# A change to a kernel

A Trainium2 kernel in raw Bass. Each change is traced through the code before it is run; then its result is given, and at the end why.

## The inputs

From the reference program:

~~~python
D_MODEL = 1024
BATCH = 1
SEQ = 256
DEPTH = 2
N_HEADS = 16
HEAD_DIM = D_MODEL // N_HEADS
MOBA_BLOCK = 256
MOBA_TOPK = 3
Q_CHUNK = 32
ROPE_THETA = 10000.0
RWKV_HEAD = 64
RWKV_HEADS = D_MODEL // RWKV_HEAD
DECAY_LORA = 64
AAA_LORA = 64
GATE_LORA = 128
LNX_EPS = 64e-5
D_FF = ((8 * D_MODEL // 3 + 127) // 128) * 128
CONV_WIDTH = 3
N_MIXERS = 2
N_ATTN_LAYERS = (DEPTH + N_MIXERS - 1) // N_MIXERS
N_RWKV_LAYERS = DEPTH // N_MIXERS
RMS_EPS = 1e-6
_first_inputs = first_inputs
_narrow_inputs = first_inputs
CHUNK = 64
Q_BLOCK = 128
MEM_LEN = 256
ROPE_THETA_2 = 500000.0
LN_EPS = 1e-5
DEEPNORM_ALPHA = (2.0 * DEPTH) ** 0.25
DEEPNORM_BETA = (8.0 * DEPTH) ** -0.25
DIFF_HEADS = 8
DIFF_HEAD_DIM = 64
DIFF_ROPE_DIM = DIFF_HEAD_DIM // 4
MLA_HEADS = 8
MLA_Q_RANK = 256
MLA_KV_RANK = 256
MLA_ROPE_DIM = 32
MLA_NOPE_DIM = 96
MLA_V_DIM = 128
IDX_HEADS = 16
IDX_DIM = 64
IDX_ROPE_DIM = IDX_DIM // 4
IDX_TOPK_MAX = 256
MEM_HEADS = 4
N_GROUPS = 4
EXPERTS_PER_GROUP = 4
def setup_inputs(seed=0):
    out = dict(first_inputs(seed))
    for name, value in second_inputs(seed + 1).items():
        if name != "x":
            out[name + "_2"] = value
    return out
def setup_inputs(seed=0):
    import zlib
    import numpy as np
    out = dict(_drawn_inputs(seed))
    spreads = {}
    factors = {'a_lambda_2': 8.0,
     'a_subln_g_2': 8.0,
     'b_q_norm_g_2': 8.0,
     'b_kv_norm_g_2': 8.0,
     'moe_b_group_2': 8.0,
     'moe_b_expert_2': 8.0}
    for name, (base, spread) in spreads.items():
        noise = np.random.default_rng([zlib.crc32(name.encode()), seed]).standard_normal(out[name].shape)
        drawn = base * np.exp(spread * noise) if base else spread * noise
        out[name] = jnp.asarray(drawn.astype(out[name].dtype))
    for name, factor in factors.items():
        out[name] = (out[name] * factor).astype(out[name].dtype)
    return out
~~~

## The kernel

This version passes the check below. Parts that the changes do not touch are left out, as marked.

~~~python
import math
from collections import namedtuple
from contextlib import ExitStack, contextmanager
import numpy as np
import concourse.bass as bass
from concourse import mybir
F32 = mybir.dt.float32
F32R = mybir.dt.float32r
I32 = mybir.dt.int32
ALU = mybir.AluOpType
ACT = mybir.ActivationFunctionType
AX = mybir.AxisListType.X
P = 128
SEQ = 256
D = 1024
T = SEQ // P
KD = D // P
COLS = 512
F_FF = ((8 * D // 3 + 127) // 128) * 128
FT = F_FF // P
FU = FT // 2
N_EXPERTS, N_GROUPS, PER_GROUP, EXPERT_FF = 16, 4, 4, 512
EU = N_EXPERTS * EXPERT_FF // (2 * P)
EPG = 4
SLOTS_E = 64
# ... lines 26 to 42 left out
ROUTE = N_GROUPS + N_EXPERTS
BLK = 2048
# ... lines 45 to 54 left out
Norm = namedtuple("Norm", "kind gain bias src first")
class Signal:
    def __init__(self, sem):
        self.sem, self.base, self.count = sem, 0, 0
    def up(self, step=1, runs=1):
        self.count += step * runs
        return self.sem
    def at(self, n):
        return self.base + n
def build_program(nc, d, out):
    with ExitStack() as ctx:
        def sb(name, shape, dt=F32):
            return ctx.enter_context(nc.sbuf_tensor(name, shape, dt))
        ring = sb("ring", [P, SLOTS, UNIT])
        h = sb("h", [P, T, D])
        xT = sb("xT", [P, KD, SEQ])
# ... lines 71 to 77 left out
        stat = sb("stat", [P, 128])
        overflow = sb("overflow", [P, 1], I32)
# ... lines 80 to 101 left out
        def bank(b):
            return ps[:, b, :]
        def blk(i):
            return span(i, i + 1)
        def fill(pe, n, b=7):
            wide = ident[:].rearrange("p (o f) -> p o f", o=1).broadcast_to([P, 2, P])
            for _ in range(n):
                pe.matmul(bank(b)[:, 0:2 * P].rearrange("p (o f) -> p o f", o=2), ident[:], wide, start=True, stop=True, skip_group_check=True)
# ... lines 110 to 113 left out
        def col(name, i, n=1):
            return cols[:, COL[name] + i:COL[name] + i + n]
        signals = {}
        def sig(name):
            if name not in signals:
                signals[name] = Signal(ctx.enter_context(nc.semaphore(name)))
            return signals[name]
# ... lines 121 to 124 left out
        def link(eng, name, ins, step=1):
# ... lines 126 to 181 left out
        unscaled = []
# ... lines 183 to 186 left out
            link(dve, "dve_step", dve.scalar_tensor_tensor(x, x, scale, product, ALU.mult, ALU.add))
# ... lines 188 to 200 left out
        ms, std, rstd, shift, warm = stat[:, 2:4], stat[:, 4:6], stat[:, 6:8], stat[:, 36:38], stat[:, 38:39]
# ... lines 202 to 217 left out
                link(dve, "dve_step", dve.tensor_tensor(ms, mean, mean, ALU.mult))
# ... lines 219 to 221 left out
        def norm_dve(dve, norm):
            root, inv_ready, ready = sig("row_root"), sig("inverse_ready"), sig("normed_dve")
            mean_squares(dve, norm.kind, norm.first)
            dve.wait_ge(root.sem, root.at(1))
            if norm.kind == "ln":
                link(dve, "dve_step", dve.reciprocal(rstd, std))
                dve.scalar_tensor_tensor(shift, mean, -1.0, rstd, ALU.mult, ALU.mult).then_inc(inv_ready.up(), 1)
            else:
                dve.reciprocal(rstd, std).then_inc(inv_ready.up(), 1)
                dve.wait_ge(inv_ready.sem, inv_ready.at(1))
            for c in row_halves():
                if norm.kind == "ln":
                    ins = dve.tensor_scalar(h[:, 0, c], h[:, 0, c], mean[:, 0:1], rstd[:, 0:1], ALU.subtract, ALU.mult)
                else:
                    ins = dve.tensor_scalar(norm.src[:, 0, c], h[:, 0, c], rstd[:, 0:1], None, ALU.mult)
                ins.then_inc(ready.up(), 1)
        def norm_act(act, norm):
            ms_ready, root, inv_ready, ready = sig("mean_square"), sig("row_root"), sig("inverse_ready"), sig("normed_act")
            act.wait_ge(ms_ready.sem, ms_ready.at(1))
            act.activation(std, ms, ACT.Sqrt).then_inc(root.up(), 1)
            act.wait_ge(inv_ready.sem, inv_ready.at(1))
            for c in row_halves():
                if norm.kind == "ln":
                    ins = act.activation(h[:, 1, c], h[:, 1, c], ACT.Identity, bias=shift[:, 1:2], scale=rstd[:, 1:2])
                else:
                    ins = act.activation(norm.src[:, 1, c], h[:, 1, c], ACT.Copy, scale=rstd[:, 1:2])
                ins.then_inc(ready.up(), 1)
        def norm_pe(pe, norm, place, after):
            ready, tp = [sig("normed_dve"), sig("normed_act")], sig("transposed")
            for f in range(2):
                for t in range(T):
                    pe.wait_ge(ready[t].sem, ready[t].at(f + 1))
                    for k in range(4 * f, 4 * f + 4):
                        ins = pe.transpose(place(k)[:, t * P:(t + 1) * P], norm.src[:, t, k * P:(k + 1) * P], ident[:])
                        if t == T - 1 and k in after:
                            ins.then_inc(tp.up(after[k]), after[k])
# ... lines 258 to 262 left out
        def norm_x_act(act, norm, xs, k):
            tp, made, high, split = sig("transposed"), sig("x_made"), sig("x_high"), sig("x_split")
# ... lines 265 to 276 left out
        def norm_x_dve(dve, norm, xs, k):
            high, split = sig("x_high"), sig("x_split")
# ... lines 279 to 284 left out
        def split_norm(kind, gain, bias=None, z=None, first=False):
# ... lines 286 to 288 left out
        def norm(kind, gain, bias=None, z=None):
            norm = Norm(kind, gain, bias, z if kind == "rms" else h, False)
            def place(k):
                return bank(k // 2)[:, (k % 2) * SEQ:(k % 2 + 1) * SEQ]
            with new_block() as block:
                tp = sig("transposed")
                @block.scalar
                def _(act):
                    norm_act(act, norm)
                    for k in (0, 1, 4, 5):
                        act.wait_ge(tp.sem, tp.at((k | 1) + 1))
                        if bias is None:
                            act.activation(xT[:, k, :], place(k), ACT.Copy, scale=gain[:, k:k + 1])
                        else:
                            act.activation(xT[:, k, :], place(k), ACT.Identity, bias=bias[:, k:k + 1], scale=gain[:, k:k + 1])
                @block.vector
                def _(dve):
                    norm_dve(dve, norm)
                    for k in (2, 3, 6, 7):
                        dve.wait_ge(tp.sem, tp.at((k | 1) + 1))
                        if bias is None:
                            dve.tensor_scalar(xT[:, k, :], place(k), gain[:, k:k + 1], None, ALU.mult)
                        else:
                            dve.tensor_scalar(xT[:, k, :], place(k), gain[:, k:k + 1], bias[:, k:k + 1], ALU.mult, ALU.add)
                @block.tensor
                def _(pe):
                    fill(pe, 3)
                    norm_pe(pe, norm, place, {1: 2, 3: 2, 5: 2, 7: 2})
                    fill(pe, 4)
            if kind != "rms":
                unscaled.append(bias is not None)
        def norm_out(store):
            with new_block() as block:
                ms_ready, root, inv_ready, rows_in, done = sig("mean_square"), sig("row_root"), sig("inverse_ready"), sig("rows_loaded"), sig("rows_done")
# ... lines 323 to 349 left out
        def transpose_all(pairs, scale=None):
            with new_block() as block:
                tp, free = sig("transposed"), [sig("act_evacuated"), sig("dve_evacuated")]
# ... lines 353 to 389 left out
            link(dve, "dve_step", dve.tensor_tensor(b[:, :, half:rot], v[:, :, 0:half], wide(sin[:, half:rot]), ALU.mult))
# ... lines 391 to 401 left out
        def split_operands(bufs, width):
            close_part()
            with ExitStack() as space:
                opened[0] += 1
                yield [[space.enter_context(nc.sbuf_tensor(f"{name}_{x}{opened[0]}", shape, F32R))[:] for x in "hl"]
# ... lines 407 to 410 left out
        def split_projection(block, j0, units, src, xs, ws, act_evac, dve_evac, act_first=None, act_between=None, dve_between=None, norm=None):
            x_high, x_split, high, split, used = (sig(x) for x in ("x_high", "x_split", "weights_high", "weights_split", "chunk_used"))
# ... lines 413 to 576 left out
        def attention(maps, q, k, v, dv, o, scale, masked, work, diff=False):
# ... lines 578 to 646 left out
                                link(dve, "dve_step", dve.tensor_scalar(rs[:, b, :], rs[:, b, :], nlam[:], None, ALU.mult))
# ... lines 648 to 703 left out
            def step(ins):
                link(dve, "dve_step", ins)
# ... lines 706 to 739 left out
        def ffn_stage(n_units, layer, norm, row_src=(), ahead=()):
# ... lines 741 to 744 left out
            with ExitStack() as space:
                def parts_of(name, shape):
                    return [space.enter_context(nc.sbuf_tensor(f"{name}_{x}{layer}", shape, F32R))[:] for x in "hl"]
# ... lines 748 to 753 left out
                number = {x: q for q, x in enumerate(order)}
# ... lines 755 to 762 left out
                with new_block() as block:
                    x_ready, high, split, used = (sig(x) for x in ("x_split", "weights_high", "weights_split", "chunk_used"))
# ... lines 765 to 769 left out
                    def _(pe):
# ... lines 771 to 776 left out
                        for u, c in order:
                            pe.wait_ge(split.sem, split.at(number[u, c] + 1))
                            w = [chunk(part, u, c) for part in range(2)]
                            if c < 4:
                                if c == 0 and u >= 2:
                                    pe.wait_ge(hid_ready.sem, hid_ready.at(u - 1))
                                for k in range(KD):
                                    if number[u, c] == 0:
                                        pe.wait_ge(x_ready.sem, x_ready.at(k + 1))
                                    mm = three(pe, bank(2 * (u % 2) + c // 2)[:, (c % 2) * SEQ:(c % 2 + 1) * SEQ], [x[:, k, :] for x in w], [x[:, k, :] for x in xs],
                                               k == 0, k == KD - 1)
                            elif u < n_units - 1:
                                pe.wait_ge(hid_ready.sem, hid_ready.at(u + 1))
                                for t in range(T):
                                    for n in range(2):
                                        mm = quarter(u, c, t, n)
# ... lines 793 to 796 left out
                        for t in range(T):
                            for n in range(2):
                                for c in (4, 5):
                                    mm = quarter(n_units - 1, c, t, n)
# ... lines 801 to 803 left out
                    def _(act):
# ... lines 805 to 817 left out
                        for u in range(n_units + 1):
# ... lines 819 to 822 left out
                            if u < n_units:
# ... lines 824 to 830 left out
                                for f in range(2):
                                    ft = 2 * u + f
                                    act.activation(conv[:, b, f, :], g[:, f, :], ACT.Identity, bias=col("conv_b", layer * FT + ft),
                                                   scale=col("conv_w", (layer * 3 + 2) * FT + ft)).then_inc(biased.up(), 1)
# ... lines 835 to 901 left out
        def rwkv():
# ... lines 903 to 920 left out
            with new_block() as block:
                mix_ready, mm, evac = sig("mix_ready"), sig("product_ready"), sig("act_evacuated")
# ... lines 923 to 925 left out
                    link(dve, "dve_step", dve.tensor_tensor(xx[:, :, 1:SEQ], xT[:, :, 0:SEQ - 1], xT[:, :, 1:SEQ], ALU.subtract))
                    link(dve, "dve_step", dve.tensor_scalar(xx[:, :, 0:1], xT[:, :, 0:1], -1.0, None, ALU.mult))
# ... lines 928 to 1014 left out
            with new_block() as block:
# ... lines 1016 to 1028 left out
                def _(dve):
                    def step(ins):
                        link(dve, "dve_step", ins)
                    for m in range(KD):
                        dve.tensor_scalar(kk[:, m, :], kx[:, m, :], col("k_k", m), None, ALU.mult).then_inc(kk_raw.up(), 1)
# ... lines 1034 to 1049 left out
                    dve.tensor_tensor(sgm, cum, sgm, ALU.subtract).then_inc(diff_ready.up(), 1)
# ... lines 1051 to 1068 left out
                def _(act):
# ... lines 1070 to 1072 left out
                    act.activation(root, bank(0)[0:HEADS, 0:SEQ], ACT.Sqrt).then_inc(nrm.up(), 1)
                    act.wait_ge(rk_ready.sem, rk_ready.at(1))
                    act.wait_ge(cum_ready.sem, cum_ready.at(1))
                    act.activation(scratch, cum, ACT.Exp, scale=DECAY).then_inc(exp_ready.up(), 1)
                    act.wait_ge(diff_ready.sem, diff_ready.at(1))
                    act.wait_ge(exp_ready.sem, exp_ready.at(1))
                    act.activation(cum, cum, ACT.Exp, scale=-DECAY).then_inc(exp_ready.up(), 1)
                    act.activation(sgm, sgm, ACT.Exp, scale=DECAY).then_inc(exp_ready.up(), 1)
# ... lines 1081 to 1105 left out
            X = [spare[:, 4096 + i * 512:4608 + i * 512].rearrange("p (m s) -> p m s", m=KD) for i in range(2)]
# ... lines 1107 to 1132 left out
            with new_block() as block:
# ... lines 1134 to 1138 left out
                def wait(eng, name, count):
                    eng.wait_ge(n[name].sem, n[name].at(count))
                @block.sync
                def _(sp):
                    sp.dma_start(rows[:, 0, :], d["lnx_w"].rearrange("(o f) -> o f", o=1).broadcast_to([P, D])).then_inc(c_in.up(16), 16)
                    sp.dma_start(rows[:, 1, :], d["lnx_b"].rearrange("(o f) -> o f", o=1).broadcast_to([P, D])).then_inc(c_in.up(16), 16)
# ... lines 1145 to 1251 left out
                def _(act):
# ... lines 1253 to 1270 left out
                    for c in range(NCH):
# ... lines 1272 to 1296 left out
                        act.activation(stat[64:128, 32:48], stat[64:128, 16:32], ACT.Sqrt).then_inc(sig("row_root").up(), 1)
# ... lines 1298 to 1301 left out
                def _(dve):
                    def step(ins):
                        link(dve, "dve_step", ins)
# ... lines 1305 to 1331 left out
                    def gate(c):
                        wait(dve, "z_turned", c + 1)
                        dve.tensor_tensor(xT[:, :, c * CHUNK:(c + 1) * CHUNK], by_pair(bank(M_BANK)), gT[:, :, c * CHUNK:(c + 1) * CHUNK], ALU.mult).then_inc(n["z_gated"].up(), 1)
                    dve.wait_ge(masks_in.sem, masks_in.count)
# ... lines 1336 to 1340 left out
                    for c in range(NCH):
# ... lines 1342 to 1356 left out
                        dve.tensor_tensor(rows3(Y), rows3(Y), by_head(sm), ALU.subtract).then_inc(sig("centred").up(), 1)
# ... lines 1358 to 1363 left out
                        dve.tensor_scalar(stat[64:128, 16:32], sm, 1.0 / HD, LNX_EPS, ALU.mult, ALU.add).then_inc(sig("mean_square").up(), 1)
# ... lines 1365 to 1383 left out
        def ln_cols(i):
            return col("ln_g", i * KD, KD), col("ln_b", i * KD, KD)
# ... lines 1386 to 1389 left out
        def differential():
# ... lines 1391 to 1399 left out
            with new_block() as block:
# ... lines 1401 to 1403 left out
                def _(pe):
                    fill(pe, 14)
                @block.scalar
                def _(act):
                    act.activation(blk(2), blk(5), ACT.Square).then_inc(sq.up(), 1)
                    act.wait_ge(ms.sem, ms.at(1))
                    act.activation(stat[:, 16:32], stat[:, 0:16], ACT.Sqrt).then_inc(root.up(), 1)
                @block.vector
                def _(dve):
                    dve.wait_ge(sq.sem, sq.at(1))
                    link(dve, "dve_step", dve.tensor_reduce(stat[:, 0:16], blk(2).rearrange("p (a f) -> p a f", f=P), AX, ALU.add))
                    dve.tensor_scalar(stat[:, 0:16], stat[:, 0:16], 1.0 / P, LN_EPS, ALU.mult, ALU.add).then_inc(ms.up(), 1)
                    link(dve, "dve_step", dve.tensor_scalar(stat[:, 48:49], col("subln", 0), 1.0 - LAMBDA_INIT, None, ALU.mult))
                    dve.wait_ge(root.sem, root.at(1))
                    link(dve, "dve_step", dve.reciprocal(stat[:, 32:48], stat[:, 16:32]))
                    link(dve, "dve_step", dve.tensor_tensor(o3, o3, stat[:, 32:48].rearrange("p (a o) -> p a o", o=1).broadcast_to([P, 16, P]), ALU.mult))
            transpose_all([(o, xT)], scale=stat[:, 48:49])
            project(2, residual=ALPHA, row_src=(d["ln_g"][0], d["ln_b"][0]))
        def cross_attention(layer):
            project_features(xT, fm(2), norm=split_norm("ln", *ln_cols(3 * layer)))
            o = tok(3)
            attention(4, lambda m, t: [fm(2)[:, 2 * m + i, t * P:(t + 1) * P] for i in range(2)], lambda m: [memK[:, 2 * m + i, :] for i in range(2)],
                      lambda m, kt: memV[:, kt, m * 256:(m + 1) * 256], 256, lambda m, t: o[:, t, m * 256:(m + 1) * 256],
# ... lines 1427 to 1436 stand in the diff
            w = space.enter_context(nc.sbuf_tensor(f"routing{layer}", [P, BLK], F32))[:]
            put, *parts_h = [space.enter_context(nc.sbuf_tensor(f"{x}{layer}", [P, BLK], F32R))[:] for x in ("places", "token_h", "token_l")]
            parts_h = [x.rearrange("p (t f) -> p t f", t=T) for x in parts_h]
            lg, key = w[:, 0:40].rearrange("p (t n) -> p t n", t=T), w[:, 40:48].rearrange("p (t n) -> p t n", t=T)
            gsel, es = w[:, 48:56].rearrange("p (t n) -> p t n", t=T), w[:, 56:64].rearrange("p (t n) -> p t n", t=T)
# ... lines 1442 to 1447 left out
            comb = stat[:, 64:96].rearrange("p (t g e) -> p t g e", t=T, g=4)
            bias, rank = w[:, 192:212], w[:, 212:216]
            sel, place = w[:, 224:256].rearrange("p (t g e) -> p t g e", t=T, g=4), w[:, 256:288]
            tri, ones, slot_no = w[:, 512:512 + P], w[:, 640:640 + P], w[:, 768:768 + SLOTS_E]
            hids = w[:, 1024:1152].rearrange("p (f s) -> p f s", f=2)
            put_w = blk(2)
# ... lines 1454 to 1457 left out
            QUAD = 4 * SLOTS_E
            UQ = EU // N_GROUPS
            QUARTERS = [(t, c) for t in range(T) for c in range(2)]
            rowsE = span(4, 6).rearrange("p (e s) -> p e s", e=N_EXPERTS)
            hid = blk(3)[:, 0:1024].rearrange("p (b f s) -> p b f s", b=2, f=2)
            act_out = blk(3)[:, 1024:2048].rearrange("p (b f s) -> p b f s", b=2, f=2)
# ... lines 1464 to 1469 stand in the diff
                return n // UQ + 1 < N_GROUPS and n % UQ in (1, 2, 5, 6)
            def aside(n):
                return sum(sw_at(m) or gather_at(m) for m in range(n + 1))
# ... lines 1473 to 1479 stand in the diff
                first_out, x_act, x_dve, put_weighted, aside_done, aside_out, silu_done, hid_made, hid_turned, hid_ready, y_copied = (sig(f"{x}{layer}") for x in (
                    "first_gathered", "first_copied_act", "first_copied_dve", "places_weighted", "aside_done", "aside_copied", "silu_done",
                    "expert_hidden_made", "hidden_turned", "hidden_copied", "outputs_copied"))
                def runs(eng, body):
                    for u in range(EPG):
# ... lines 1485 to 1492 left out
                def at(i, u):
                    return i * EPG + u
                def either(eng, dense, sparse):
                    eng.wait_ge(known.sem, known.at(1))
                    counts = {s: s.count for s in signals.values()}
                    full = eng.value_load(overflow[0:1, 0:1], min_val=0, max_val=1)
                    with eng.If(full == 0):
                        sparse()
                    for s, n in counts.items():
                        s.count = n
                    with eng.Else():
                        dense()
                def scale(dve):
                    unscaled[:] = scale_bias
                    scale_rows(dve)
                    dve.tensor_copy(stat[:, 40:41], stat[:, 36:37]).then_inc(scaled.up(), 1)
                def load_rows(act):
                    act.wait_ge(scaled.sem, scaled.at(1))
                    for n, r in enumerate(row_src):
                        act.dma_start(rows[:, n, :], r.rearrange("(o f) -> o f", o=1).broadcast_to([P, D])).then_inc(rows_in.up(16), 16)
                def gate_up_weights(j):
                    return ring[:, j % SLOTS, 0:DOWN_AT].rearrange("p (g k n) -> p g k n", g=2, k=KD)
                def down_weights(j):
# ... lines 1516 to 1527 stand in the diff
                    n = N_EXPERTS
                    pe.matmul(bank(1)[:, 0:n], tri, s0, start=True, stop=True)
                    for o, a in ((n, tri), (2 * n, ones)):
# ... lines 1531 to 1537 stand in the diff
                            for f in range(2):
                                for k in range(4):
                                    last = pe.transpose(bank(2 * t + f)[:, k * P:(k + 1) * P], h[:, t, (4 * f + k) * P:(4 * f + k + 1) * P], ident[:])
                        last.then_inc(turned.up(), 1)
                        pe.wait_ge(x_made.sem, x_made.at(1))
                        for e in range(N_EXPERTS):
                            if e >= 8 and e % 2 == 0:
                                pe.wait_ge(weights_in.sem, weights_in.at(e // 2 - 3))
                            for t in range(T):
                                c = comb[:, t, e // 4, e % 4:e % 4 + 1].broadcast_to([P, P])
# ... lines 1548 to 1581 left out
                    def sparse():
# ... lines 1583 to 1589 left out
                        def gate_up(n):
# ... lines 1591 to 1594 left out
                            for k in range(KD):
                                if n == 0 and k % 2 == 0:
                                    copied = (x_act, x_dve)[k // 2 % 2]
                                    pe.wait_ge(copied.sem, copied.at(k // 4 + 1))
# ... lines 1599 to 1602 left out
                        def scatter(e, done=None):
                            pe.wait_ge(aside_out.sem, aside_out.at(aside(e // 2 * 4)))
                            pe.wait_ge(y_copied.sem, y_copied.at(e + 1))
                            for t, c in QUARTERS:
# ... lines 1607 to 1609 left out
                                if done is not None:
                                    last.then_inc(done.up(), 1)
                        def down(n):
# ... lines 1613 to 1615 left out
                            for f in range(2):
                                for c in range(2):
                                    last = pe.matmul(bank(2)[c * SLOTS_E:(c + 1) * SLOTS_E, :], hids[:, f, :], wd[:, f, c * 512:(c + 1) * 512],
                                                     start=(n % 2 == 0 and f == 0), stop=(n % 2 == 1 and f == 1), skip_group_check=True)
                            last.then_inc(dn.up(), 1)
                        def work_aside(n):
# ... lines 1622 to 1626 left out
                            if sw_at(n):
                                e0 = 4 * q + u // 2
                                pe.wait_ge(put_weighted.sem, put_weighted.at(1 if q == 0 else 2))
                                for e in (e0, e0 + 1):
                                    for t in range(T):
                                        at = ((e - e0) * T + t) * P
                                        for c in range(2):
                                            last = pe.matmul(bank(3)[c * SLOTS_E:(c + 1) * SLOTS_E, at:at + P], put_w[:, t * D + e * SLOTS_E:t * D + (e + 1) * SLOTS_E], ident[:],
                                                             start=True, stop=True, skip_group_check=True)
                            else:
                                pe.wait_ge(placed.sem, placed.at(2))
                                k0 = {1: 0, 2: 2, 5: 4, 6: 6}[u]
                                for k in (k0, k0 + 1):
                                    last = gather(3, q + 1, k, k - k0)
                            last.then_inc(aside_done.up(), 1)
                        def turn(n):
                            pe.wait_ge(hid_made.sem, hid_made.at(n + 1))
                            up = slice(SLOTS_E, 2 * SLOTS_E)
# ... lines 1645 to 1651 stand in the diff
                            last = gather(4 + k // 2, 0, k, k % 2)
                            if k % 2:
# ... lines 1654 to 1662 left out
                        down(EU - 1)
                        scatter(N_EXPERTS - 1, summed)
# ... lines 1665 to 1671 stand in the diff
                    act.wait_ge(e_in.sem, e_in.at(2))
                    act.activation(de, dm, ACT.Exp).then_inc(e_out.up(), 1)
                    act.activation(stat[:, 41:42], ident[:, 0:1], ACT.Silu)
                    def dense():
                        act.wait_ge(turned.sem, turned.at(1))
                        for t in range(T):
                            for f in range(2):
                                ins = act.copy(xT[:, 4 * f:4 * f + 4, t * P:(t + 1) * P], bank(2 * t + f).rearrange("p (k s) -> p k s", k=4))
# ... lines 1680 to 1691 left out
                    def sparse():
                        def input_rows(b, q, k, at):
                            return act.activation(xs[q % 2][:, k, :], bank(b)[:, at * QUAD:(at + 1) * QUAD], ACT.Identity, bias=shift[:, k:k + 1], scale=gain[:, k:k + 1])
# ... lines 1695 to 1699 left out
                        for n in range(EU):
                            q, u = n // UQ, n % UQ
                            act.wait_ge(gu.sem, gu.at(n + 1))
                            act.activation(sg[SLOTS_E:2 * SLOTS_E, :], bank(0)[0:SLOTS_E, 0:2 * P], ACT.Silu).then_inc(silu_done.up(), 1)
# ... lines 1704 to 1722 left out
                def _(dve):
                    def step(ins):
                        link(dve, "dve_step", ins)
                    def w4(x):
                        return x.rearrange("p (t o) -> p t o", o=1).broadcast_to([P, T, 4])
                    wr = rank.rearrange("p (o n) -> p o n", o=1).broadcast_to([P, T, 4])
                    def first_max(x, m, onehot):
                        step(dve.tensor_reduce(m, x, AX, ALU.max))
                        step(dve.tensor_tensor(key, x, w4(m), ALU.is_equal))
# ... lines 1732 to 1743 stand in the diff
                        el = lg[:, t, 4:ROUTE].rearrange("p (g e) -> p e g", g=4)
                        ins = dve.tensor_tensor(eg[:, t], el, gsel[:, t:t + 1, :].broadcast_to([P, 4, 4]), ALU.mult)
                    step(ins)
                    step(dve.tensor_reduce(es, eg, AX, ALU.add))
                    first_max(es, m1, oh1)
                    step(dve.scalar_tensor_tensor(es2, oh1, MASKED, es, ALU.mult, ALU.add))
                    first_max(es2, m2, oh2)
                    dve.tensor_tensor(dm, m2, m1, ALU.subtract).then_inc(e_in.up(), 1)
                    step(dve.tensor_tensor(tmp, oh1, oh2, ALU.add))
                    for t in range(T):
# ... lines 1754 to 1759 stand in the diff
                    step(dve.tensor_tensor(den, den, gsum, ALU.mult))
                    step(dve.reciprocal(w1, den))
# ... lines 1762 to 1764 left out
                    step(dve.tensor_tensor(tmp, oh1, oh2, ALU.add))
                    for t in range(T):
# ... lines 1767 to 1783 stand in the diff
                        def body(i, u, r):
                            b = u % 2
                            up = bank(2 * b + 1).rearrange("p (f s) -> p f s", f=2)
# ... lines 1787 to 1790 left out
                            dve.tensor_tensor(act_out[:, b], act_out[:, b], e.broadcast_to([P, 2, SEQ]), ALU.mult).then_inc(weighted.up(1, r), 1)
# ... lines 1792 to 1794 left out
                    def sparse():
                        for m in (1, 3):
                            dve.wait_ge(first_out.sem, first_out.at(m + 1))
# ... lines 1798 to 1803 stand in the diff
                        up = slice(SLOTS_E, 2 * SLOTS_E)
                        for n in range(EU):
                            dve.wait_ge(silu_done.sem, silu_done.at(n + 1))
                            dve.tensor_tensor(hid_tok[up, :], sg[up, :], bank(0)[up, 0:2 * P], ALU.mult).then_inc(hid_made.up(), 1)
                            dve.wait_ge(hid_turned.sem, hid_turned.at(n + 1))
                            dve.tensor_copy(hids, bank(1)[:, 0:2 * SLOTS_E].rearrange("p (f s) -> p f s", f=2)).then_inc(hid_ready.up(), 1)
                            if n == 9:
                                scale(dve)
                    either(dve, dense, sparse)
                    for n, (t, c) in enumerate(QUARTERS):
# ... lines 1814 to 1820 left out
                def _(sp):
                    sp.dma_start(bias, d["route_b"][layer].rearrange("(o f) -> o f", o=1).broadcast_to([P, ROUTE])).then_inc(got.up(16), 16)
                    sp.dma_start(w[:, 512:512 + 2 * P + SLOTS_E], d["slots"]).then_inc(got.up(16), 16)
                    sp.dma_start(rank, d["rank"].rearrange("(o f) -> o f", o=1).broadcast_to([P, 4])).then_inc(got.up(16), 16)
# ... lines 1825 to 1839 left out
        def sparse_mla():
# ... lines 1841 to 1847 left out
            with new_block() as block:
                mm, ev, dv = sig("product_ready"), sig("act_evacuated"), sig("dve_evacuated")
                sq, ms, root, ready, tp = sig("row_stats"), sig("mean_square"), sig("row_root"), sig("normed"), sig("transposed")
# ... lines 1851 to 1853 left out
                def _(pe):
                    arrived(pe, j0)
                    w = ring[:, j0 % SLOTS, 0:KD * B_IN].rearrange("p (k n) -> p k n", k=KD)
                    for t in range(T):
                        for c in range(2):
                            for k in range(KD):
                                last = pe.matmul(bank(2 * t + c)[:, 0:B_IN // 2], xT[:, k, t * P:(t + 1) * P], w[:, k, halves[c]:halves[c + 1]], start=(k == 0), stop=(k == KD - 1))
                            last.then_inc(mm.up(), 1)
                    unit_done(j0, mm)
                    for t in range(T):
# ... lines 1864 to 1866 left out
                        last.then_inc(tp.up(), 1)
# ... lines 1868 to 1871 left out
                    last.then_inc(tp.up(), 1)
                @block.scalar
                def _(act):
                    for t in range(T):
                        for c in range(2):
                            act.wait_ge(mm.sem, mm.at(2 * t + c + 1))
# ... lines 1878 to 1883 left out
                    act.activation(stat[:, 8:12], stat[:, 4:8], ACT.Sqrt).then_inc(root.up(), 1)
                    act.wait_ge(tp.sem, tp.at(T + 1))
# ... lines 1886 to 1889 left out
                def _(dve):
                    def step(ins):
                        link(dve, "dve_step", ins)
                    step(dve.memset(kpad, 0.0))
                    dve.wait_ge(sq.sem, sq.at(4))
                    dve.tensor_scalar(stat[:, 4:8], stat[:, 0:4], 1.0 / Q_RANK, LN_EPS, ALU.mult, ALU.add).then_inc(ms.up(), 1)
# ... lines 1896 to 1914 left out
                    for t in range(T):
                        dve.wait_ge(tp.sem, tp.at(t + 1))
# ... lines 1917 to 1921 left out
            with new_block() as block:
                mm, ev = sig("product_ready"), sig("act_evacuated")
                @block.tensor
                def _(pe):
# ... lines 1926 to 1928 left out
                    for a in range(2):
                        for c in range(2):
                            for t in range(T):
# ... lines 1932 to 1935 left out
                                last.then_inc(mm.up(), 1)
# ... lines 1937 to 1941 left out
                    for hd in range(KD):
# ... lines 1943 to 1946 left out
                        if hd % 2:
                            last.then_inc(mm.up(), 1)
                            n += 1
                    for c in range(2):
                        for t in range(T):
# ... lines 1952 to 1954 left out
                            last.then_inc(mm.up(), 1)
# ... lines 1956 to 1959 left out
                def _(act):
                    n = 0
                    for a in (q_tok, qi_tok):
                        for c in range(2):
                            for t in range(T):
                                act.wait_ge(mm.sem, mm.at(n + 1))
                                act.copy(a[:, t, c * 512:(c + 1) * 512], bank(n % 8)).then_inc(ev.up(), 1)
                                n += 1
                    for hd in range(0, KD, 2):
                        act.wait_ge(mm.sem, mm.at(n + 1))
                        act.copy(kT[0:96, hd:hd + 2, :], bank(n % 8)[0:96, :].rearrange("p (a s) -> p a s", a=2)).then_inc(ev.up(), 1)
                        n += 1
                    for c in range(2):
                        for t in range(T):
                            act.wait_ge(mm.sem, mm.at(n + 1))
# ... lines 1975 to 1990 left out
            with new_block() as block:
                mm, ev, summed = sig("product_ready"), sig("act_evacuated"), [sig("early_scores_summed"), sig("late_scores_summed")]
# ... lines 1993 to 1995 left out
                def _(pe):
                    for i in range(IDX_HEADS):
# ... lines 1998 to 2002 left out
                        last.then_inc(mm.up(), 1)
                    fill(pe, 24)
                @block.scalar
                def _(act):
                    for i in range(IDX_HEADS):
                        act.wait_ge(mm.sem, mm.at(i + 1))
# ... lines 2009 to 2011 left out
                        act.activation(relus[:, i % 4, 0:P + SEQ], bank(i % 4)[:, 0:P + SEQ], ACT.Relu).then_inc(ev.up(), 1)
                @block.vector
                def _(dve):
# ... lines 2015 to 2028 left out
                    for _ in range(TOPK // 8):
                        for t, (lo, hi) in enumerate(SUM):
                            dve.max(top8[:, t, :], left[:, lo:hi]).then_inc(found[t].up(), 1)
                        for t, (lo, hi) in enumerate(SUM):
                            dve.wait_ge(found[t].sem, found[t].count)
                            dve.match_replace(left[:, lo:hi], top8[:, t, :], left[:, lo:hi], TAKEN).then_inc(found[t].up(), 1)
                        for t in range(T):
                            dve.wait_ge(found[t].sem, found[t].count)
# ... lines 2037 to 2084 left out
    before, upto = (s_ < t_).astype(f), (s_ <= t_).astype(f)
# ... lines 2086 to 2133 left out
~~~

## The check

Each version is built for the chip and then run in the instruction-level simulator with its race detector on. The run must end, and the outputs must be finite and agree with the reference within bounds. A version can fail by a data race, a semaphore race, a deadlock, NaN or inf, wrong values, a read of memory that it has not written, or a refusal by the build. The simulator fills memory that was never written with NaN and refuses most reads of bytes that still belong to an earlier tile.

## Change 1, to the kernel above

~~~diff
--- before.py
+++ after.py
@@ -1427,10 +1427,10 @@
                       256 ** -0.5, False, (blk(4), blk(5)))
             transpose_all([(o, xT)])
             project(2, residual=ALPHA, row_src=(d["ln_g"][3 * layer + 1], d["ln_b"][3 * layer + 1]))
-            norm("ln", *ln_cols(3 * layer + 1))
         def mixture(layer, gain, shift, store=None):
             row_src = (d["ln_g"][3 * layer + 2], d["ln_b"][3 * layer + 2])
-            scale_bias, unscaled[:] = list(unscaled), []
+            scale_bias, unscaled[:] = list(unscaled) + [True], []
+            own_norm = Norm("ln", gain, shift, h, False)
             close_part()
             space = ExitStack()
             opened[0] += 1
@@ -1464,6 +1464,8 @@
             j0 = next_unit(EU)
             moe_i = moe_at.index(j0)
             steps = EU // EPG
+            def turned_rows(k):
+                return bank(k // 2)[:, (k % 2) * SEQ:(k % 2 + 1) * SEQ]
             def sw_at(n):
                 return n % UQ in (0, 4)
             def gather_at(n):
@@ -1473,7 +1475,7 @@
             with new_block() as block:
                 got, mm, e_in, e_out = sig("small_loaded"), sig("product_ready"), sig("max_ready"), sig("exps_ready")
                 chosen, placed, known, high = sig("experts_chosen"), sig("tokens_placed"), sig("overflow_known"), sig("tokens_high")
-                low = sig("tokens_low")
+                low, from_act, from_dve = sig("tokens_low"), sig("x_from_act"), sig("x_from_dve")
                 gu, dn, summed, scaled, rows_in = sig("gate_up_done"), sig("down_done"), sig("experts_summed"), sig("rows_scaled"), sig("rows_loaded")
                 turned, x_made, weights_out, weights_in, act_ready, weighted, dense_hid = (sig(f"{x}{layer}") for x in (
                     "rows_turned", "input_made", "weight_rows_ready", "weight_rows_copied", "dense_gate_active", "gate_weighted", "dense_hidden"))
@@ -1516,12 +1518,16 @@
                     return ring[:, j % SLOTS, DOWN_AT:UNIT].rearrange("p (f n) -> p f n", f=2)
                 @block.tensor
                 def _(pe):
-                    for t in range(T):
-                        for k in range(KD):
-                            last = pe.matmul(bank(0)[:, t * ROUTE:(t + 1) * ROUTE], xT[:, k, t * P:(t + 1) * P], col("route", (layer * KD + k) * ROUTE, ROUTE),
-                                             start=(k == 0), stop=(k == KD - 1))
+                    fill(pe, 3)
+                    norm_pe(pe, own_norm, turned_rows, {1: 2, 3: 2, 5: 2, 7: 2})
+                    for n, (k, copied, count) in enumerate([(0, from_act, 1), (2, from_dve, 1), (1, from_act, 2), (3, from_dve, 2),
+                                                            (4, from_act, 3), (6, from_dve, 3), (5, from_act, 4), (7, from_dve, 4)]):
+                        pe.wait_ge(copied.sem, copied.at(count))
+                        for t in range(T):
+                            last = pe.matmul(bank(4)[:, t * ROUTE:(t + 1) * ROUTE], xT[:, k, t * P:(t + 1) * P], col("route", (layer * KD + k) * ROUTE, ROUTE),
+                                             start=(n == 0 and t == 0), stop=(n == KD - 1), skip_group_check=True)
                     last.then_inc(mm.up(), 1)
-                    fill(pe, 6)
+                    fill(pe, 11)
                     pe.wait_ge(got.sem, got.at(48))
                     pe.wait_ge(chosen.sem, chosen.at(1))
                     s0, s1 = [sel[:, t].rearrange("p g e -> p (g e)") for t in range(T)]
@@ -1531,7 +1537,7 @@
                         pe.matmul(bank(1)[:, o:o + n], a, s1, start=True, stop=False)
                         last = pe.matmul(bank(1)[:, o:o + n], ones, s0, start=False, stop=True)
                     last.then_inc(mm.up(), 1)
-                    fill(pe, 1)
+                    fill(pe, 4)
                     def dense():
                         pe.wait_ge(scaled.sem, scaled.at(1))
                         for t in range(T):
@@ -1645,7 +1651,6 @@
                             for f in range(2):
                                 last = pe.transpose(bank(1)[:, f * SLOTS_E:(f + 1) * SLOTS_E], hid_tok[up, f * P:(f + 1) * P], ident[up, up])
                             last.then_inc(hid_turned.up(), 1)
-                        fill(pe, 2)
                         pe.wait_ge(low.sem, low.at(T))
                         pe.wait_ge(placed.sem, placed.at(1))
                         for k in range(KD):
@@ -1665,7 +1670,13 @@
                     either(pe, dense, sparse)
                 @block.scalar
                 def _(act):
+                    norm_act(act, own_norm)
+                    tp, halves_in = sig("transposed"), [sig("normed_dve"), sig("normed_act")]
+                    for k in (0, 1, 4, 5):
+                        act.wait_ge(tp.sem, tp.at((k | 1) + 1))
+                        act.activation(xT[:, k, :], turned_rows(k), ACT.Identity, bias=shift[:, k:k + 1], scale=gain[:, k:k + 1]).then_inc(from_act.up(), 1)
                     for t in range(T):
+                        act.wait_ge(halves_in[t].sem, halves_in[t].at(2))
                         act.copy(parts_h[0][:, t, :], h[:, t, :]).then_inc(high.up(), 1)
                     act.wait_ge(e_in.sem, e_in.at(1))
                     act.activation(gexp, gexp, ACT.Exp).then_inc(e_out.up(), 1)
@@ -1732,12 +1743,14 @@
                         step(dve.tensor_tensor(key, key, wr, ALU.mult))
                         step(dve.tensor_reduce(kmx, key, AX, ALU.max))
                         step(dve.tensor_tensor(onehot, key, w4(kmx), ALU.is_equal))
-                    for t in range(T):
-                        dve.wait_ge(high.sem, high.at(t + 1))
-                        dve.tensor_tensor(parts_h[1][:, t, :], h[:, t, :], parts_h[0][:, t, :].bitcast(F32), ALU.subtract).then_inc(low.up(), 1)
+                    norm_dve(dve, own_norm)
+                    tp = sig("transposed")
+                    for k in (2, 3, 6, 7):
+                        dve.wait_ge(tp.sem, tp.at((k | 1) + 1))
+                        dve.tensor_scalar(xT[:, k, :], turned_rows(k), gain[:, k:k + 1], shift[:, k:k + 1], ALU.mult, ALU.add).then_inc(from_dve.up(), 1)
                     dve.wait_ge(mm.sem, mm.at(1))
                     dve.wait_ge(got.sem, got.at(48))
-                    step(dve.tensor_tensor(lg, bank(0)[:, 0:T * ROUTE].rearrange("p (t n) -> p t n", t=T), bias.rearrange("p (o n) -> p o n", o=1).broadcast_to([P, T, ROUTE]), ALU.add))
+                    step(dve.tensor_tensor(lg, bank(4)[:, 0:T * ROUTE].rearrange("p (t n) -> p t n", t=T), bias.rearrange("p (o n) -> p o n", o=1).broadcast_to([P, T, ROUTE]), ALU.add))
                     first_max(lg[:, :, 0:4], gmx, gsel)
                     dve.tensor_tensor(gexp, lg[:, :, 0:4], w4(gmx), ALU.subtract).then_inc(e_in.up(), 1)
                     for t in range(T):
@@ -1754,6 +1767,21 @@
                         g = gsel[:, t, :].rearrange("p (g o) -> p g o", o=1).broadcast_to([P, 4, 4])
                         ins = dve.tensor_tensor(sel[:, t], tmp[:, t:t + 1, :].broadcast_to([P, 4, 4]), g, ALU.mult)
                     ins.then_inc(chosen.up(), 1)
+                    for t in range(T):
+                        dve.wait_ge(high.sem, high.at(t + 1))
+                        dve.tensor_tensor(parts_h[1][:, t, :], h[:, t, :], parts_h[0][:, t, :].bitcast(F32), ALU.subtract).then_inc(low.up(), 1)
+                    dve.wait_ge(mm.sem, mm.at(2))
+                    step(dve.tensor_reduce(stat[:, 0:1], bank(1)[:, T * N_EXPERTS:(T + 1) * N_EXPERTS], AX, ALU.max))
+                    dve.tensor_scalar(overflow[:], stat[:, 0:1], float(SLOTS_E), None, ALU.is_gt).then_inc(known.up(), 1)
+                    step(dve.scalar_tensor_tensor(place, bank(1)[:, 0:T * N_EXPERTS], 1.0, w[:, 224:256], ALU.add, ALU.mult))
+                    put4, put_w4 = [x.rearrange("p (t e s) -> p t e s", t=T, e=N_EXPERTS) for x in (put, put_w)]
+                    def by_expert(x, es):
+                        return x.rearrange("p (t e o) -> p t e o", t=T, o=1)[:, :, es, :].broadcast_to([P, T, es.stop - es.start, SLOTS_E])
+                    EARLY, LATE = slice(0, 4), slice(4, N_EXPERTS)
+                    def put_places(es_):
+                        number = slot_no.rearrange("p (a b s) -> p a b s", a=1, b=1).broadcast_to([P, T, es_.stop - es_.start, SLOTS_E])
+                        dve.tensor_tensor(put4[:, :, es_, :], by_expert(place, es_), number, ALU.is_equal).then_inc(placed.up(), 1)
+                    put_places(EARLY)
                     dve.wait_ge(e_out.sem, e_out.at(2))
                     step(dve.tensor_reduce(gsum, gexp, AX, ALU.add))
                     step(dve.tensor_scalar(den, de, 1.0, None, ALU.add))
@@ -1767,17 +1795,6 @@
                         g = gsel[:, t, :].rearrange("p (g o) -> p g o", o=1).broadcast_to([P, 4, 4])
                         ins = dve.tensor_tensor(comb[:, t], tmp[:, t:t + 1, :].broadcast_to([P, 4, 4]), g, ALU.mult)
                     step(ins)
-                    dve.wait_ge(mm.sem, mm.at(2))
-                    step(dve.tensor_reduce(stat[:, 0:1], bank(1)[:, T * N_EXPERTS:(T + 1) * N_EXPERTS], AX, ALU.max))
-                    dve.tensor_scalar(overflow[:], stat[:, 0:1], float(SLOTS_E), None, ALU.is_gt).then_inc(known.up(), 1)
-                    step(dve.scalar_tensor_tensor(place, bank(1)[:, 0:T * N_EXPERTS], 1.0, w[:, 224:256], ALU.add, ALU.mult))
-                    put4, put_w4 = [x.rearrange("p (t e s) -> p t e s", t=T, e=N_EXPERTS) for x in (put, put_w)]
-                    def by_expert(x, es):
-                        return x.rearrange("p (t e o) -> p t e o", t=T, o=1)[:, :, es, :].broadcast_to([P, T, es.stop - es.start, SLOTS_E])
-                    EARLY, LATE = slice(0, 4), slice(4, N_EXPERTS)
-                    for es_ in (EARLY, LATE):
-                        number = slot_no.rearrange("p (a b s) -> p a b s", a=1, b=1).broadcast_to([P, T, es_.stop - es_.start, SLOTS_E])
-                        dve.tensor_tensor(put4[:, :, es_, :], by_expert(place, es_), number, ALU.is_equal).then_inc(placed.up(), 1)
                     def dense():
                         scale(dve)
                         dve.wait_ge(weights_in.sem, weights_in.at(PAIRS))
@@ -1798,6 +1815,8 @@
                             for k in (2 * m, 2 * m + 1):
                                 ins = dve.tensor_scalar(xs[0][:, k, :], bank(4 + m)[:, (k % 2) * QUAD:(k % 2 + 1) * QUAD], gain[:, k:k + 1], shift[:, k:k + 1], ALU.mult, ALU.add)
                             ins.then_inc(x_dve.up(), 1)
+                            if m == 1:
+                                put_places(LATE)
                         dve.wait_ge(placed.sem, placed.at(2))
                         for es_ in (EARLY, LATE):
                             dve.tensor_tensor(put_w4[:, :, es_, :], put4[:, :, es_, :].bitcast(F32), by_expert(stat[:, 64:96], es_), ALU.mult).then_inc(put_weighted.up(), 1)
~~~

### Trace

1. The diff, hunk by hunk.
- Hunk 1: `cross_attention` loses its closing `norm(...)`. `mixture` appends `True` to `scale_bias` and makes `own_norm`.
- Hunk 2: `turned_rows(k)`, PSUM banks 0 to 3.
- Hunk 3: semaphores `x_from_act` and `x_from_dve`.
- Hunk 4 (PE): 3 fills, `norm_pe`, routing matmuls into bank 4 in a new k order, 11 fills.
- Hunks 5 and 6 (PE): a fill goes from 1 to 4, and `fill(pe, 2)` goes from the sparse path.
- Hunk 7 (ACT): `norm_act`, four xT copies, waits on `halves_in` before `parts_h[0]`.
- Hunk 8 (DVE): `norm_dve`, four xT copies, `lg` read from bank 4; the `low` writes leave this place.
- Hunk 9 (DVE): `low`, the overflow test, `place` and `put_places(EARLY)` come before the `e_out` wait.
- Hunk 10: the old overflow and placement block goes.
- Hunk 11: `put_places(LATE)` now runs inside `sparse()`, after m == 1.

2. Transposes. With f=0, t=0 writes k 0..3, then t=1 does, and `after` raises `tp` by 2 at k=1 and at k=3. ACT's wait for k=0,1 is `tp.at(2)`: bank 0 is finished for both t. DVE's wait for k=2,3 is `tp.at(4)`, bank 1. With f=1, 6 and 8 cover banks 2 and 3. No bank is read while PE still writes it; `tp.at((k | 1) + 1)` orders each.

3. Routing in bank 4. Does one start for two column groups lose sums? The first matmul (n=0, t=0) clears the bank's bits. For t=1 at n=0, start is False, its columns have clear bits, so it overwrites, as the Trainium skill's page on PSUM states. Later n adds. The k order 0,2,1,3,4,6,5,7 with counts 1,1,2,2,3,3,4,4 matches ACT's order 0,1,4,5 and DVE's 2,3,6,7. All eight k are summed, and xT is written before each read.

4. Bank reuse. Count matmuls write bank 1 after `chosen`; DVE's reads of bank 1 for k=2,3 were waited on through `from_dve` 1 and 2. `gather(4 + k // 2, ...)` rewrites bank 4, which DVE read for `lg`, long before `known`, which every engine awaits in `either`. DVE's `place` read of bank 1 comes after `known`; PE's next write there in the sparse arm, in `turn(0)`, waits for `hid_made`, which DVE raises later. These are ordered.

5. The h rows. ACT's high copy of t=0 waits for two increments of `normed_dve`; t=1 waits for its own two. DVE's low part waits for `high`. `scale(dve)` changes h later on DVE, after `mm.at(1)` has covered PE's transposes. Name clash: in `mixture`, `shift` is the bias parameter, while `norm_dve` and `norm_act` close over the outer `stat[:, 36:38]`; each gets the right one. How `scale_rows` treats `unscaled` lies in left-out lines.

6. The moved `low` and `known`. PE waits for `low.at(T)` and `placed.at(1)` before the first gathers. DVE raises `low` before `known`, so no cycle appears. DVE's LATE placement waits only for `first_out` 2 and 4, raised by gathers that need only EARLY. PE's `work_aside(1)` waits for `placed.at(2)`. In the first layer this runs through.

7. Counting of `placed`. Does moving one increment into a branch keep the bookkeeping right? `either` takes `counts = {s: s.count for s in signals.values()}`, traces `sparse()`, then sets `s.count = n` back, and traces `dense()`. What remains in `s.count` afterwards is dense's total. Before the change both placements stood before `either`, so both branches ended at 2. Now EARLY stands before it (count 1), LATE calls `placed.up()` in sparse (count 2), the restore puts 1 back, and dense has no `put_places`; the diff adds none there. The recorded count ends at 1, while the semaphore ends at 2 on the sparse path.

8. Does the name save it? The semaphores raised only in sparse (`first_gathered`, `silu_done`, `hidden_turned`, `put_weighted` and so on) are made as `sig(f"{x}{layer}")`. `placed` is `sig("tokens_placed")`, shared by every layer. `sig` returns the same `Signal`, and `at(n)` is `base + n`. The place where `base` is set is left out; the class has `base` and `count` so that blocks continue from the recorded count, and a `wait` is always base plus n. `mixture(layer, ...)`, `ln_g` at `3 * layer + 2` and layer-suffixed names show that it is called for more than one layer.

9. Second call, with layer 0 having gone sparse. Recorded base is 1, real value is 2. PE: `pe.wait_ge(placed.sem, placed.at(1))` waits for 2, already met before layer 1 places anything. Are other orders left? PE in `either` waits for `known`, and DVE raises that at `overflow`, before `place` and before `put_places(EARLY)`. `low` is raised earlier still. So gathers reading `put` on PE have nothing printed that orders them after DVE's `is_equal` into `put4[:, :, 0:4, :]`. Lines 1583 to 1589 of sparse are left out, but they were written when `placed.at(1)` did this work.

10. Further on in that layer, `work_aside(1)` waits for `placed.at(2)` = 3. The EARLY increment of layer 1 makes it 3, so gathers for q+1 = 1 (a LATE group) can read `put` before `put_places(LATE)`; DVE's own wait for 3 is likewise met early. The same fault twice.

11. If layer 0 went dense, the value stays 1, base is 1, and layer 1 is right. 256 tokens with two experts each over 16 average 32 per expert against 64 slots, so sparse is the expected branch, though the biases times 8 leave some doubt.

12. The remaining hunks: fills write only bank 7 from PE, in PE order before any gather there; removing `fill(pe, 2)` takes no wait away. Operands of the added ACT and DVE instructions are PSUM to SBUF with one tensor input each, legal.

13. Weighed: the norm merge is well ordered. The fault met first is the stale `tokens_placed` count in the second mixture: PE reads `put` unordered with DVE's write of it. Wrong or NaN rows could follow, but the unordered access should be reported as a data race first.

Verdict before the run: it fails with a data race (chance of passing: 17 in 100).

### Result

The version failed with a data race.

~~~text
RaceCondition: Single-core race (core 0)
READ(places1) without proper synchronization with prior op WRITE(places1) which is DVE instruction #1761, but this READ is only synchronized with DVE instructions through #1759.
Prior Instruction I-19313 : DVE TensorTensor wait:S[dve_step]>=319 out=[dt.float32r@places1_set:[[2048, 128], [1024, 2], [1, 256]]] in=[dt.float32@routing1_set+256:[[2048, 128], [16, 2], [1, 4], [0, 64]], dt.float32@routing1_set+768:[[2048, 128], [0, 2], [0, 4], [1, 64]]] op=AluOpType.is_equal  update:S[tokens_placed]++1
Current Instruction I-17176 :  PE Matmult wait:S[tokens_placed]>=2 out=[dt.float32@ps_set+2048:[[4096, 128], [1, 256]]] in=[dt.float32r@places1_set:[[2048, 128], [1, 256]], dt.float32r@token_h1_set:[[2048, 128], [1, 128]]] start_tensor_calc=True stop_tensor_calc=False tile_size=(128, 128) tile_position=(0, 0) 
~~~

## Trying a fix

Steps 7 to 9 found it: the PE Matmult's `S[tokens_placed]>=2` is base 1 plus `placed.at(1)`, met by layer 0's two increments before DVE #1761 writes `places1`. Each layer needs its own count from zero, as `put_weighted` has; this also cures `placed.at(2)` in step 10.

~~~diff
--- before.py
+++ after.py
@@ -1475,5 +1475,5 @@
             with new_block() as block:
                 got, mm, e_in, e_out = sig("small_loaded"), sig("product_ready"), sig("max_ready"), sig("exps_ready")
-                chosen, placed, known, high = sig("experts_chosen"), sig("tokens_placed"), sig("overflow_known"), sig("tokens_high")
+                chosen, placed, known, high = sig("experts_chosen"), sig(f"tokens_placed{layer}"), sig("overflow_known"), sig("tokens_high")
                 low, from_act, from_dve = sig("tokens_low"), sig("x_from_act"), sig("x_from_dve")
                 gu, dn, summed, scaled, rows_in = sig("gate_up_done"), sig("down_done"), sig("experts_summed"), sig("rows_scaled"), sig("rows_loaded")
~~~

With a name per layer, `placed.at(1)` waits for the early placement and `placed.at(2)` for the late one in each call, whichever branch the earlier layer took. Layer 0's waits keep their values. The patch costs one more semaphore, and other holders are partly left out. A second fault in layer 1 could still show, but the other new signals rise outside the branches. Chance of passing: 88 in 100.

The patched version passed the check.

The pass confirms that the separate names remove the reported race; the patched version was not run on a chip. It cures the fault, adds no wait and keeps `put_places(LATE)` in `sparse()`. "Each layer needs its own count from zero" says too much: one increment of `placed` in `dense()` would also leave the real and the recorded count at 2 after either arm (not run). The recorded count still ends one short after a sparse run, but no printed line reuses that name. The cause's "base 1 plus `placed.at(1)`" counts the base twice: `at` returns `self.base + n`, already 2.

## Why change 1 failed

The rule comes from the code: `either` keeps only the count of the arm traced last, so for later waits to be exact, each arm that can run must leave a semaphore that is reused later at the recorded count. Before the change both placements stood ahead of `either`, which kept that count exact on either path. A chip can meet the fault too: the Trainium skill's architecture overview calls unsynchronised access by independent engines a real hazard, and PE could gather with unwritten places (not run).

The trace in hindsight. Step 7 decided it, and step 9 gave the pair and the value that the wait needs. Three statements are false. Step 6: the LATE placement does not wait for `first_out` 4; it stands under `if m == 1:`, after the wait for 2 and before the wait for 4. Step 8: "a `wait` is always base plus n"; `dve.wait_ge(masks_in.sem, masks_in.count)` is not. Step 12: "PSUM to SBUF with one tensor input each" fits the new xT copies; the added `norm_dve` and `norm_act` calls normalise `h` from SBUF to SBUF, and the moved `low` subtraction takes two SBUF tensors.

Step 10's second PE fault overlooks that `gate_up(0)` waits for `x_dve` 2 at k=6, which DVE raises after LATE; if `work_aside(1)` follows on PE (order left out), the checker likely sees that read as ordered. The patched version makes the wait for `placed.at(2)` exact anyway. Steps 8 and 9 rested on the unseen setting of `base` and on lines 1583 to 1589; the result bears both out, and settles step 11's doubt: layer 0 went sparse.

To carry over. When an increment moves into one arm of a runtime branch, compare the recorded count with the real value after each arm; if the semaphore is reused later, a recorded count below the real value can let later waits pass early, and one above it can leave them unmet.
